# A change to a kernel

A Trainium2 kernel in raw Bass. Each change is traced through the code before it is run; then its result is given, and at the end why.

## The inputs

From the reference program:

~~~python
D_MODEL = 1024
BATCH = 1
SEQ = 1024
DEPTH = 1
DEC_BATCH = 8
DEC_SEQ = 4
PAST_LEN = 4096
PAGE_SIZE = 128
POOL_WINDOWS = (2, 4, 8, 16)
N_POOL_GROUPS = len(POOL_WINDOWS)
POOL_WIDTH = D_MODEL // 2
POOL_GROUP = POOL_WIDTH // N_POOL_GROUPS
POOL_HIST = max(POOL_WINDOWS) - 1
ATTN_GROUPS = ((128, 1), (512, 4), (2048, 16))
N_ATTN_GROUPS = len(ATTN_GROUPS)
HEAD_DIM = 64
HEADS_PER_GROUP = D_MODEL // 256
GROUP_WIDTH = HEADS_PER_GROUP * HEAD_DIM
ROPE_THETA = 10000.0
QB = 128
D_FF = 11 * D_MODEL // 4
CONV_W = 3
RMS_EPS = 1e-6
GATE_OFF = POOL_WIDTH + 3 * N_ATTN_GROUPS * GROUP_WIDTH
IN_WIDTH = GATE_OFF + 2 * D_MODEL
kernel_name = 'hybrid_pool_dilated_attn_convffn_step'
_drawn_inputs = setup_inputs
def setup_inputs(seed: int = 0) -> dict:
    key = jax.random.key(seed)
    ks = iter(jax.random.split(key, 32))
    def nrm(shape, scale):
        return scale * jax.random.normal(next(ks), shape, jnp.float32)
    wb = [min(w, PAST_LEN) for w, _ in ATTN_GROUPS]
    kvs = (DEPTH, DEC_BATCH)
    hd = (HEADS_PER_GROUP, HEAD_DIM)
    return {
        'x_prompt': nrm((BATCH, SEQ, D_MODEL), 1.0),
        'x_sample': nrm((DEC_BATCH, DEC_SEQ, D_MODEL), 1.0),
        'state_pool': nrm((DEPTH, DEC_BATCH, POOL_HIST, POOL_WIDTH), 1.0),
        'cache_k_w128': nrm(kvs + (wb[0],) + hd, 1.0),
        'cache_v_w128': nrm(kvs + (wb[0],) + hd, 1.0),
        'cache_k_w512': nrm(kvs + (wb[1],) + hd, 1.0),
        'cache_v_w512': nrm(kvs + (wb[1],) + hd, 1.0),
        'cache_k_w2048': nrm(kvs + (wb[2],) + hd, 1.0),
        'cache_v_w2048': nrm(kvs + (wb[2],) + hd, 1.0),
        'state_ffn_conv': nrm((DEPTH, DEC_BATCH, CONV_W - 1, 2 * D_FF), 1.0),
        'norm_mix_pre': 1.0 + nrm((DEPTH, D_MODEL), 0.05),
        'norm_mix_post': 1.0 + nrm((DEPTH, D_MODEL), 0.05),
        'norm_ffn_pre': 1.0 + nrm((DEPTH, D_MODEL), 0.05),
        'norm_ffn_post': 1.0 + nrm((DEPTH, D_MODEL), 0.05),
        'w_in': nrm((DEPTH, D_MODEL, IN_WIDTH), D_MODEL ** -0.5),
        'b_gate': nrm((DEPTH, 2 * D_MODEL), 0.1),
        'pool_w': nrm((DEPTH, N_POOL_GROUPS, POOL_GROUP, POOL_GROUP), POOL_GROUP ** -0.5),
        'pool_scale': 1.0 + nrm((DEPTH, POOL_WIDTH), 0.1),
        'w_branch_pool': nrm((DEPTH, POOL_WIDTH, D_MODEL), POOL_WIDTH ** -0.5),
        'w_branch_attn': nrm((DEPTH, GROUP_WIDTH, D_MODEL), GROUP_WIDTH ** -0.5),
        'w_out': nrm((DEPTH, D_MODEL, D_MODEL), D_MODEL ** -0.5),
        'ffn_w_up': nrm((DEPTH, D_MODEL, 2 * D_FF), D_MODEL ** -0.5),
        'ffn_conv_w': nrm((DEPTH, CONV_W, 2 * D_FF), CONV_W ** -0.5),
        'ffn_conv_b': nrm((DEPTH, 2 * D_FF), 0.02),
        'ffn_w_down': nrm((DEPTH, D_FF, D_MODEL), D_FF ** -0.5),
    }
def setup_inputs(seed=0):
    import zlib
    import numpy as np
    out = dict(_drawn_inputs(seed))
    spreads = {}
    factors = {'ffn_conv_b': 3.542}
    for name, (base, spread) in spreads.items():
        noise = np.random.default_rng([zlib.crc32(name.encode()), seed]).standard_normal(out[name].shape)
        drawn = base * np.exp(spread * noise) if base else spread * noise
        out[name] = __import__('jax').numpy.asarray(drawn.astype(out[name].dtype))
    for name, factor in factors.items():
        out[name] = (out[name] * factor).astype(out[name].dtype)
    return out
~~~

## The kernel

This version passes the check below. Parts that the changes do not touch are left out, as marked.

~~~python
from contextlib import ExitStack
import numpy as np
import concourse.bass as bass
from concourse import mybir
F32 = mybir.dt.float32
F32R = mybir.dt.float32r
ALU = mybir.AluOpType
ACT = mybir.ActivationFunctionType
AX_X = mybir.AxisListType.X
P = 128
D = 1024
KC = D // P
TP = 1024
NB, NT = 8, 4
TS = NB * NT
T = TP + TS
PAST = 4096
NH, DH = 4, 64
GW = NH * DH
# ... lines 20 to 22 left out
QKV = 3 * GW
POOLS = (2, 4, 8, 16)
PW = 512
# ... lines 26 to 28 left out
FC = F // P
SCALE = DH ** -0.5
EPS = 1e-6
NTILE = 9
LAST = T - P
OWN = P - TS
# ... lines 35 to 61 left out
def build(nc, io):
    ctx = ExitStack()
    with ctx:
# ... lines 65 to 67 left out
        def at(offset):
            place = [base + offset]
            def sb(name, shape, dt=F32):
                t = nc.alloc_sbuf_tensor_at(name, shape, dt, offset=place[0])
                place[0] += -(-4 * int(np.prod(shape[1:])) // 64) * 64
                assert place[0] <= nc.sbuf_usable_end, name
                return t
            sb.end = lambda: place[0] - base
            return sb
        sb = at(0)
# ... lines 78 to 83 left out
        eps = sb("eps", [P, 1])
# ... lines 85 to 87 left out
        ss = sb("ss", [P, 2, NTILE])
        rms = sb("rms", [P, 2, NTILE])
        rstd = sb("rstd", [P, 2, NTILE])
# ... lines 91 to 105 left out
        hT_hi = sb("hT_hi", [P, KC, T], F32R)
        hT_lo = sb("hT_lo", [P, KC, T], F32R)
        V = sb.end()
        sb = at(V)
        xnat = sb("xnat", [P, NTILE, D])
        X_END = sb.end()
        hn = [sb(f"hn{s}", [P, D]) for s in range(2)]
        gb = sb("gb", [P, D])
        junk = sb("junk", [P, D])
# ... lines 115 to 117 left out
        sb = at(V)
# ... lines 119 to 126 left out
        sb = at(N_END)
# ... lines 128 to 130 left out
        sb = at(V)
# ... lines 132 to 145 left out
        sb = at(SAMPLES)
# ... lines 147 to 149 left out
        Y = X_END
        sb = at(Y)
        poolT_hi = sb("poolT_hi", [P, 4, T], F32R)
        poolT_lo = sb("poolT_lo", [P, 4, T], F32R)
# ... lines 154 to 156 left out
        sb = at(Y)
        sga = sb("sga", [P, KC, T])
        assert SAMPLES >= Z
        EW = 16 + TP + NB * 20
        sb = at(V)
# ... lines 162 to 172 left out
        assert sb.end() <= Y
        sb = at(V)
# ... lines 175 to 178 left out
        an = sb("an", [P, NTILE - 1, GW])
# ... lines 180 to 184 left out
        assert sb.end() <= Y
        sb = at(V)
        attnT_hi = sb("attnT_hi", [P, 2, T], F32R)
        attnT_lo = sb("attnT_lo", [P, 2, T], F32R)
        wo_stage = [sb(f"wo_stage{k}", [P, D]) for k in range(4)]
        assert sb.end() <= Y
        sb = at(Y)
        mg_hi = [sb(f"mg_hi{s}", [P, KC, P], F32R) for s in range(2)]
        mg_lo = [sb(f"mg_lo{s}", [P, KC, P], F32R) for s in range(2)]
# ... lines 194 to 207 stand in the diff
        cacc = [[sb(f"cacc{s}{j}", [P, T]) for j in range(3)] for s in range(2)]
        cgel = sb("cgel", [P, T])
        cact = [sb(f"cact{s}", [P, T]) for s in range(2)]
        chist = sb("chist", [P, 2, P])
        ctail = [sb(f"ctail{s}", [P, 2 + 2 * NB]) for s in range(2)]
        cnat = sb("cnat", [2 + 2 * NB, 2, P])
        sb = at(HT)
        wd_stage = [sb(f"wd_stage{s}", [P, D]) for s in range(2)]
        wd_hi = [sb(f"wd_hi{s}", [P, D], F32R) for s in range(2)]
        wd_lo = [sb(f"wd_lo{s}", [P, D], F32R) for s in range(2)]
# ... lines 218 to 220 left out
        gfin = sb("gfin", [P, D])
        fjunk = sb("fjunk", [P, D])
        ytmp = [sb(f"ytmp{s}", [P, D]) for s in range(2)]
        assert sb.end() <= V
        PS = ctx.enter_context(nc.psum_tensor("PS", [P, 8, 512], F32))
        zs = nc.dram_tensor("zs", (NG, T, QKV), F32, kind="Internal").ap()
        os_ = nc.dram_tensor("os", (NG, TP, OW), F32, kind="Internal").ap()
# ... lines 228 to 241 left out
        def rows_of(dram, g, i, u):
# ... lines 243 to 245 left out
            if g == 1:
                v = dram[1, 0:TP].rearrange("(n p r) c -> n r p c", p=P, r=4)
# ... lines 248 to 257 left out
        eps_set = sem("eps_set")
        par_turned = sem("par_turned")
        par_done = sem("par_done")
        x_in = [sem(f"x_in{n}") for n in range(3)]
        gain_in = sem("gain_in")
        ss_done = sem("ss_done")
        rms_done = [sem(f"rms_done{n}") for n in range(2)]
        rstd_done = [sem(f"rstd_done{n}") for n in range(2)]
        hn_ready = [sem(f"hn_ready{n}") for n in range(2)]
        ht_turned = [sem(f"ht_turned{n}") for n in range(2)]
        ht_hi = [sem(f"ht_hi{n}") for n in range(2)]
        ht_done = [sem(f"ht_done{n}") for n in range(2)]
# ... lines 270 to 308 left out
        p_out_lo = sem("p_out_lo")
        pw_split = sem("pw_split")
        p_nat = sem("p_nat")
        sig_done = sem("sig_done")
        merge_done = sem("merge_done")
# ... lines 314 to 345 left out
        o_x2 = sem("o_x2")
# ... lines 347 to 371 left out
        PAIR_GP, PAIR_GA, PAIR_BA, PAIR_UP = 2, 10, 14, 15
# ... lines 373 to 377 left out
        def _(sp):
            def load_x(sems, waits=None):
                sp.dma_start(xnat[:, 0:4, :], xp[0:512].rearrange("(n p) d -> p n d", p=P)).then_inc(sems[0], 16)
                sp.dma_start(xnat[:, 4:8, :], xp[512:1024].rearrange("(n p) d -> p n d", p=P)).then_inc(sems[1], 16)
                sp.dma_start(xnat[0:OWN, 8, :], xp[LAST:TP]).then_inc(sems[2], 16)
                sp.dma_start(xnat[OWN:P, 8, :], xs).then_inc(sems[2], 16)
            load_x(x_in)
            sp.dma_start(gb[:, :], io["norm_mix_pre"][0].partition_broadcast(P)).then_inc(gain_in, 16)
# ... lines 386 to 396 left out
            def load_qw_group(g):
                c0 = g * QKV + PW
# ... lines 399 to 414 left out
            with sp.Fori(0, 2) as i:
                for m, (u, g) in enumerate(UNITS):
                    sp.wait_ge(a_pv, i * NU + (m + (4 if g == 2 else 1)))
                    for part, rows in rows_of(zs, g, i, u):
                        sp.dma_start(qkv[g][u % SLOTS[g]][part, :], rows).then_inc(qkv_in[g][u % SLOTS[g]], 16)
# ... lines 420 to 446 left out
            def load_gated(c):
                q = c * 2 + 2 * (PAIR_GP - GATE // P)
# ... lines 449 to 457 left out
            sp.wait_ge(p_out_lo, 4)
            sp.wait_ge(p_nat, 1)
            load_rows(0)
            with sp.Fori(GATE // P + 1, GATE // P + KC) as c:
                load_gated(c)
                load_rows(c - GATE // P)
            with sp.Fori((GATE + D) // (2 * P), (GATE + 2 * D) // (2 * P)) as c:
                q = c * 2 + 2 * (PAIR_GA - (GATE + D) // (2 * P))
# ... lines 466 to 477 left out
                if k >= 4:
                    sp.wait_ge(wo_lo_done, k - 3)
                sp.dma_start(wo_stage[k % 4][:, :], w_out[:, k, :]).then_inc(qw_in[k % 4], 16)
            sp.wait_ge(wo_lo_done, KC)
# ... lines 482 to 488 stand in the diff
                q = f * 2 + 2 * PAIR_UP
                load_tw(q, 0, w_up[:, :, bass.ds(f * P, P)], KC)
                load_tw(q + 1, 1, w_up[:, :, bass.ds(f * P + F, P)], KC)
            def load_history(f):
# ... lines 493 to 499 left out
            with sp.Fori(0, NB) as b:
# ... lines 501 to 506 left out
            with sp.Fori(2 * NB, FC - 1) as f:
# ... lines 508 to 511 left out
            sp.dma_start(gfin[:, :], io["norm_ffn_post"][0].partition_broadcast(P)).then_inc(gain_in, 16)
            for s in range(2):
                sp.wait_ge(act_out[s], 16 * FC // 2)
            for G in range(3):
                c0 = 3 * P * G
                wide = min(3 * P, T - c0)
                with sp.Fori(0, FC // 2) as i:
                    for s in range(2):
# ... lines 520 to 523 left out
                        sp.dma_start(as_stage[s][:, 0:wide], acts[bass.ds(f * P, P), c0:c0 + wide]).then_inc(wd_in[s], 16)
# ... lines 525 to 530 left out
        def _(pool):
            pool.memset(eps[:, :], EPS).then_inc(eps_set, 1)
            def store_qkv(g):
                for n in range(NTILE):
                    part = slice(OWN, P) if n == 8 else slice(0, P)
                    rows = slice(TP, T) if n == 8 else slice(n * P, n * P + P)
                    pool.wait_ge(rope_done, g * 9 + (n + 1 + 3))
                    pool.dma_start(zs[bass.ds(g, 1), rows, 0:2 * GW].rearrange("a p c -> (a p) c"),
                                   zr[n % 3][part, :]).then_inc(zr_out[n % 3], 16)
                for n in range(NTILE):
                    part = slice(OWN, P) if n == 8 else slice(0, P)
                    rows = slice(TP, T) if n == 8 else slice(n * P, n * P + P)
                    pool.wait_ge(vr_ready, g * 9 + (n + 1 + 3))
                    pool.dma_start(zs[bass.ds(g, 1), rows, 2 * GW:QKV].rearrange("a p c -> (a p) c"),
                                   vr[n % 3][part, :]).then_inc(vr_out[n % 3], 16)
# ... lines 546 to 552 left out
            with pool.Fori(0, 2) as i:
                for m in range(NU + 3):
                    if m < NU:
# ... lines 556 to 558 left out
                        pool.tensor_tensor(qb[s][:, :, :], k, qb[s][:, :, :], ALU.mult).then_inc(s_prod, 1)
                    if m >= 3:
                        u, g = UNITS[m - 3]
                        pool.wait_ge(a_out, i * NU + (m - 2 + 3))
                        for part, rows in rows_of(os_, g, i, u):
                            pool.dma_start(rows, ost[g][u % 2][part, :]).then_inc(ost_out[g][u % 2], 16)
            def state(dst, src):
                pool.dma_start(dst, src).then_inc(state_out, 16)
            for g, (w, _) in enumerate(WINDOWS):
                keep = min(w, TP)
                for a, name in ((1, "k"), (2, "v")):
                    state(outs[name, g, "p"][0], zs[g, TP - keep:TP, a * GW:(a + 1) * GW])
                    state(outs[name, g, "s"][:, w - NT:w, :],
                          zs[g, TP:T, a * GW:(a + 1) * GW].rearrange("(b t) c -> b t c", t=NT))
# ... lines 573 to 578 left out
            pool.wait_ge(ht_done[1], 9 + 2)
            pool.memset(chist[:, :, :], 0.0).then_inc(chist_clear, 1)
            with pool.Fori(0, FC // 2) as i:
# ... lines 582 to 591 left out
            for n in range(NTILE):
                pool.wait_ge(y_ready, n + 1)
                dst, part = (ys, slice(OWN, P)) if n == 8 else (yp[n * P:n * P + P], slice(0, P))
                pool.dma_start(dst, ytmp[n % 2][part, :]).then_inc(y_out[n % 2], 16)
        @block.tensor
        def _(pe):
            def credit(s, n):
                pe.nop().then_inc(s, n)
            for s in ht_turned:
# ... lines 601 to 604 left out
            credit(o_mm, 2)
            credit(wd_used, 2)
            def turn_tiles(u, tiles):
                def tile(n, s):
# ... lines 609 to 615 stand in the diff
                    for s in range(2):
                        tile(i * 2 + s, s)
                tile(8, 0)
            pe.wait_ge(const_in, 16 * 10)
            pe.transpose(PS[:, 6, 0:NPAR_A], par_a[:, :], ident[0:NPAR_A, 0:NPAR_A])
            pe.transpose(PS[:, 6, NPAR_A:NPAR_A + NPAR_B], par_b[:, :], ident[0:NPAR_B, 0:NPAR_B]).then_inc(par_turned, 1)
            turn_tiles(0, hn)
            def project(g, w_hi, w_lo, width, first, bank, free, done):
                for n in range(NTILE):
                    t0 = LAST if n == 8 else n * P
                    pe.wait_ge(free, g * 9 + (n + 1))
                    for k in range(KC):
                        if n == 0:
                            pe.wait_ge(qw_lo, g * 16 + (first + k + 1 + 4))
                        for j, (x, w) in enumerate(((hT_hi, w_hi), (hT_hi, w_lo), (hT_lo, w_hi))):
                            last = pe.matmul(PS[:, bank + n % 3, 0:width], x[:, k, t0:t0 + P], w[:, k, :],
                                             start=(k == 0 and j == 0), stop=(k == KC - 1 and j == 2))
                    last.then_inc(done, 1)
            pe.wait_ge(ht_done[0], 9 + 2)
            with pe.Fori(0, NG) as g:
# ... lines 636 to 690 left out
            def channels(pair, s, kc, x_hi, x_lo, free, copied):
                pe.wait_ge(tw_lo_done, pair * 2 + (s + 1 + 2))
                pe.wait_ge(free, copied)
                for k in range(kc):
                    for j, (w, x) in enumerate(((tw_hi, x_hi), (tw_hi, x_lo), (tw_lo, x_hi))):
                        for b in range(NBLK):
                            last = pe.matmul(PS[:, 3 * s + b, 0:BW], w[s][:, k, :], x[:, k, b * BW:(b + 1) * BW],
                                             start=(k == 0 and j == 0), stop=(k == kc - 1 and j == 2))
                last.then_inc(tp_done[s], 1)
# ... lines 700 to 711 left out
            channels(0, 0, KC, hT_hi, hT_lo, p_out_lo, 0)
# ... lines 713 to 717 left out
            channels(0, 1, KC, hT_hi, hT_lo, p_out_lo, 0)
# ... lines 719 to 721 left out
            last.then_inc(s_turned, 1)
            pe.wait_ge(pw_split, 2)
            map_pooled(0)
            channels(1, 0, KC, hT_hi, hT_lo, p_out_lo, 1)
# ... lines 726 to 739 stand in the diff
                        if g == 0:
                            rows = sPT[:, 0, :].rearrange("p (b t h) -> p b t h", t=NT, h=NH)[:, bass.ds(j, 1), :, h]
                            out = PS[0:DH, 6, 0:P].rearrange("p (b t h) -> p b t h", t=NT, h=NH)[:, bass.ds(j, 1), :, h]
                            last = pe.matmul(out.rearrange("p b t -> p (b t)"), vt[0][:, 0, h * DH:(h + 1) * DH],
                                             rows.rearrange("p b t -> p (b t)"), start=True, stop=True)
                            continue
                        for t in range(NT):
                            r = j * (NT * NH) + (t * NH + h)
# ... lines 748 to 754 stand in the diff
                for x in range(2):
                    for c in range(2):
                        last = pe.transpose(PS[:, 7, (2 * x + c) * P:(2 * x + c + 1) * P],
                                            an[:, 2 * i + x, c * P:(c + 1) * P], ident[:, :])
                last.then_inc(c_turned, 1)
            def attn_gates(i):
                channels(i + PAIR_GA, 0, KC, hT_hi, hT_lo, sig_done, i + (KC + 1))
                turn_attn(i)
                channels(i + PAIR_GA, 1, KC, hT_hi, hT_lo, sga_done, i + 1)
            pe.wait_ge(merge_done, KC + 1)
# ... lines 765 to 776 left out
            pe.wait_ge(sig_done, KC + 4 + 1)
            pe.wait_ge(sga_done, 4 + 1)
            for j in range(KC):
                s, bank = j // 4, 3 * (j % 2)
# ... lines 781 to 783 left out
                for k in range(2):
                    for n, (w, x) in enumerate(((tw_hi, attnT_hi), (tw_hi, attnT_lo), (tw_lo, attnT_hi))):
                        for b in range(NBLK):
                            last = pe.matmul(PS[:, bank + b, 0:BW], w[s][:, 4 * k + j % 4, :], x[:, k, b * BW:(b + 1) * BW],
# ... lines 788 to 792 left out
            pe.wait_ge(merge_done, 2 * KC + 1)
            def out_tile(n, s, first=False):
                pe.wait_ge(mg_done, n + 1)
                pe.wait_ge(o_x2, n + 1)
# ... lines 797 to 808 left out
            pe.wait_ge(o_x2, 9 + 2)
            turn_tiles(1, hn2)
            pe.wait_ge(ht_done[1], 9 + 2)
# ... lines 812 to 829 left out
            with pe.Fori(2, FC) as f:
# ... lines 831 to 835 left out
            for G in range(3):
                tiles = [(3 * G + x, (3 * G + x) % 4, x * P if 3 * G + x < 8 else LAST - 6 * P) for x in range(3)]
                def chunk(i, s, first, last):
                    q = i * 2 + (G * FC + s)
                    pe.wait_ge(wd_lo_done, q + 1 + 2)
                    for n, pair, t0 in tiles:
                        if first and n >= 4:
                            pe.wait_ge(f_free, n - 3)
                        for j, (x, w) in enumerate(((as_hi, wd_hi), (as_hi, wd_lo), (as_lo, wd_hi))):
                            for b in range(2):
                                mm = pe.matmul(PS[:, 2 * pair + b, :], x[s][:, t0:t0 + P], w[s][:, b * 512:(b + 1) * 512],
# ... lines 847 to 851 left out
                with pe.Fori(0, FC // 2 - 1) as i:
# ... lines 853 to 856 left out
        def _(act):
            def credit(s, n):
                act.nop().then_inc(s, n)
            credit(ss_done, 1)
            credit(sig_done, 1)
# ... lines 862 to 864 left out
            credit(a_qkT, 2)
            credit(a_exp, 2)
            credit(a_pT_lo, 1)
            def split_turned(u, tiles=None):
# ... lines 869 to 875 stand in the diff
                        n = i * 2 + s
                        tile(n, s, n * P, 0)
                tile(8, 0, TP, OWN)
# ... lines 879 to 896 stand in the diff
                act.wait_ge(qw_in[k % 4], g * 64 + 16 * (2 * part + k // 4 + 1))
                if k == 0:
                    act.wait_ge(used, g * 9 + part)
                act.activation(dst[:, k, :], qw_stage[k % 4][:, 0:width], ACT.Copy).then_inc(qw_hi, 1)
            def project(g, more):
                for n in range(NTILE):
# ... lines 903 to 907 left out
                for n in range(NTILE):
# ... lines 909 to 918 left out
            with act.Fori(0, NG - 1) as g:
# ... lines 920 to 926 left out
            def exps(i, m):
                u, g = UNITS[m]
                lo = blocks_of(u, g)[0][1] * P
                act.wait_ge(a_negm, i * NU + (m + 1))
                for h in range(NH):
                    last = act.activation(Pm[m % 2][:, h, lo:2 * P], Sm[m % 2][:, h, lo:2 * P], ACT.Exp,
                                          bias=negm[m % 2][:, h:h + 1], scale=SCALE,
                                          accum_out=ost[g][u % 2][:, GW + NH + h:GW + NH + h + 1])
# ... lines 935 to 950 left out
            def split_tw(pair, s, kc):
                act.wait_ge(tw_in[s], pair * 16 + 16)
                act.wait_ge(tp_done[s], pair)
                act.activation(tw_hi[s][:, 0:kc, :], tw_stage[s][:, 0:kc, :], ACT.Copy).then_inc(tw_hi_done, 1)
# ... lines 955 to 969 left out
            def pool_scaled(m):
                act.wait_ge(p_mm, m + 1)
                act.activation(poolT_hi[:, m, :], PS[:, 3 * (m % 2):3 * (m % 2) + 3, 0:BW], ACT.Copy,
                               scale=pscale[:, m:m + 1]).then_inc(p_out_hi, 1)
# ... lines 974 to 979 left out
            act.activation(P_[:, :], S_[:, :], ACT.Exp, bias=snm[:, 0:1], scale=SCALE, accum_out=sden[:, 0:1]).then_inc(s_exp, 1)
# ... lines 981 to 992 left out
            def gate(j, last):
                nxt = (PAIR_GA, KC) if last else (j + (PAIR_GP + 1), 4)
                split_tw(nxt[0], 0, KC)
                act.wait_ge(tp_done[0], j + (PAIR_GP + 1))
                act.wait_ge(merge_done, j + 1)
                act.activation(sg[:, :], PS[:, 0:3, 0:BW], ACT.Sigmoid, bias=bgate[:, bass.ds(j, 1)]).then_inc(sig_done, 1)
                split_tw(nxt[0], 1, nxt[1])
                act.wait_ge(c_diff, j + 1)
                act.activation(ce[:, :, :], cd[:, :, :], ACT.Exp, scale=SCALE).then_inc(c_exp, 1)
# ... lines 1002 to 1004 left out
            def attn_gates(i, last):
                for a, done in enumerate((sig_done, sga_done)):
                    split_tw(i + (PAIR_GA + 1), a, KC)
                    act.wait_ge(tp_done[a], i + (PAIR_GA + 1))
                    act.activation(sga[:, bass.ds(i * 2 + a, 1), :].rearrange("p a (b t) -> p (a b) t", b=NBLK),
                                   PS[:, 3 * a:3 * a + 3, 0:BW], ACT.Sigmoid,
                                   bias=bgate[:, bass.ds(i * 2 + (a + KC), 1)]).then_inc(done, 1)
# ... lines 1012 to 1016 left out
            act.wait_ge(merge_done, KC + 1)
            act.wait_ge(s_pv, NG * NB + 3)
            act.wait_ge(c_done, 8 + 1)
            with act.Fori(0, 3) as i:
# ... lines 1021 to 1023 left out
            act.activation(attnT_hi[:, :, TP:T], PS[:, 7, 0:2 * TS].rearrange("p (c t) -> p c t", c=2), ACT.Copy).then_inc(c_hi, 1)
# ... lines 1025 to 1027 left out
            act.wait_ge(merge_done, 2 * KC + 1)
            def split_merged(n, s, t0):
                act.wait_ge(o_mm, n + 1)
                act.activation(mg_hi[s][:, :, :], merged[:, :, bass.ds(t0, P)], ACT.Copy).then_inc(mg_hi_done, 1)
            def post_norm(n, s):
                act.wait_ge(o_mm, n + 1 + 2)
                act.wait_ge(ss_done, n + 9 + 1)
                act.activation(pjunk[:, :], PS[:, 2 * s:2 * s + 2, :].rearrange("p b n -> p (b n)"), ACT.Square,
                               accum_out=pss[:, 0, bass.ds(n, 1)]).then_inc(o_ss, 1)
                act.wait_ge(o_ss, n + 1)
                act.activation(prms[:, 0, bass.ds(n, 1)], pss[:, 0, bass.ds(n, 1)], ACT.Sqrt, bias=eps[:, 0:1],
                               scale=1.0 / D).then_inc(o_rms, 1)
                act.wait_ge(o_x2, n + 1 + 2)
                act.activation(pjunk[:, :], xnat[:, bass.ds(n, 1), :].rearrange("p a d -> p (a d)"), ACT.Square,
                               accum_out=ss[:, 1, bass.ds(n, 1)]).then_inc(ss_done, 1)
            split_merged(0, 0, 0)
            with act.Fori(0, 3) as i:
                split_merged(i * 2 + 1, 1, (i * 2 + 1) * P)
# ... lines 1046 to 1060 stand in the diff
                for a in range(2):
                    if not last:
                        split_tw(f + (PAIR_UP + 1), a, KC)
                    act.wait_ge(tp_done[a], f + (PAIR_UP + 1))
                    act.wait_ge(conv_done[a], f)
                    act.wait_ge(ctail_t, f)
                    act.activation(cext[a][:, 2:2 + 2 * BW], PS[:, 3 * a:3 * a + 2, 0:BW], ACT.Copy)
                    act.activation(cext[a][:, 2 + 2 * BW:2 + TP], PS[:, 3 * a + 2, 0:BW - TS], ACT.Copy)
                    act.activation(cext[a][:, 2 + TP:CW_].rearrange("p (b t) -> p b t", t=6)[:, :, 2:6],
# ... lines 1070 to 1074 left out
                    act.activation(cacc[a][0][:, :], PS[:, 3 * a:3 * a + 3, 0:BW], ACT.Identity,
                                   scale=taps[2][:, bass.ds(f + a * FC, 1)], bias=cb[:, bass.ds(f + a * FC, 1)])\
# ... lines 1077 to 1085 left out
            with act.Fori(1, FC - 1) as f:
# ... lines 1087 to 1096 left out
            for G in range(3):
                with act.Fori(1, FC // 2) as i:
# ... lines 1099 to 1103 left out
                for x in range(3):
# ... lines 1105 to 1110 left out
                    act.activation(fjunk[:, :], PS[:, 2 * pair:2 * pair + 2, :].rearrange("p b n -> p (b n)"), ACT.Square,
                                   accum_out=pss[:, 1, n:n + 1]).then_inc(o_ss, 1)
                    act.wait_ge(o_ss, 9 + n + 1)
                    act.activation(prms[:, 1, n:n + 1], pss[:, 1, n:n + 1], ACT.Sqrt, bias=eps[:, 0:1],
                                   scale=1.0 / D).then_inc(o_rms, 1)
        @block.vector
        def _(dve):
            def credit(s, n):
                dve.nop().then_inc(s, n)
            credit(ht_done[0], 2)
            credit(ht_done[1], 2)
# ... lines 1122 to 1125 left out
            credit(tw_lo_done, 2)
            credit(c_lo, 1)
            credit(s_sum, 2)
            credit(merge_done, 1)
# ... lines 1130 to 1160 stand in the diff
                dve.tensor_tensor(lo[:, k, :], qw_stage[k % 4][:, 0:width], hi[:, k, :].bitcast(F32),
                                  ALU.subtract).then_inc(qw_lo, 1)
            def project(g, more):
                for n in range(NTILE):
# ... lines 1165 to 1169 left out
                    dve.tensor_tensor(rt1[:, :].rearrange("p (h c) -> p h c", c=32),
                                      z[:, :].rearrange("p (h c) -> p h c", c=32),
                                      rope[:, n:n + 1, 0:32].to_broadcast([P, 16, 32]), ALU.mult).then_inc(rope_part, 1)
                    halves = z[:, :].rearrange("p (h a c) -> p h a c", a=2, c=32)
                    rot = rt2[:, :].rearrange("p (h a c) -> p h a c", a=2, c=32)
                    for a in range(2):
                        dve.tensor_tensor(rot[:, :, a, :], halves[:, :, 1 - a, :],
                                          rope[:, n:n + 1, 32 + 32 * a:64 + 32 * a].to_broadcast([P, 8, 32]),
                                          ALU.mult).then_inc(rope_part, 1)
# ... lines 1179 to 1189 left out
            with dve.Fori(0, NG - 1) as g:
# ... lines 1191 to 1252 left out
            def low_tw(pair, s, kc):
                dve.wait_ge(tw_hi_done, pair * 2 + (s + 1))
                dve.tensor_tensor(tw_lo[s][:, 0:kc, :], tw_stage[s][:, 0:kc, :], tw_hi[s][:, 0:kc, :].bitcast(F32),
                                  ALU.subtract).then_inc(tw_lo_done, 1)
# ... lines 1257 to 1262 left out
            dve.tensor_tensor(pw_lo[:, :, :], pw_stage[:, :, :], pw_hi[:, :, :].bitcast(F32), ALU.subtract).then_inc(pw_split, 1)
            dve.memset(pext[:, 0:16], 0.0).then_inc(p_step, 1)
            dve.memset(pext[:, 16 + TP:EW].rearrange("p (b t) -> p b t", t=20)[:, :, 0:1], 0.0).then_inc(p_step, 1)
# ... lines 1266 to 1270 left out
            def pool_tile(m):
# ... lines 1272 to 1283 left out
                dve.scalar_tensor_tensor(zp[:, TP:T].rearrange("p (b t) -> p b t", t=NT), tail[0], 1.0 / w, tail[1],
                                         ALU.mult, ALU.subtract).then_inc(p_zp, 1)
                dve.wait_ge(p_hi, m + 1)
                dve.tensor_tensor(zp_lo[:, :], zp[:, :], zp_hi[:, :].bitcast(F32), ALU.subtract).then_inc(p_lo, 1)
            def pool_scaled(m):
                dve.wait_ge(p_out_hi, m + 1)
                dve.scalar_tensor_tensor(poolT_lo[:, m, :].rearrange("p (b t) -> p b t", b=NBLK),
                                         PS[:, 3 * (m % 2):3 * (m % 2) + 3, 0:BW], pscale[:, m:m + 1],
                                         poolT_hi[:, m, :].rearrange("p (b t) -> p b t", b=NBLK).bitcast(F32),
                                         ALU.mult, ALU.subtract).then_inc(p_out_lo, 1)
# ... lines 1294 to 1307 left out
            dve.tensor_scalar(snm[:, :], smx[:, :], -SCALE, None, ALU.mult).then_inc(s_negm, 1)
# ... lines 1309 to 1321 left out
            def gated(j, last):
# ... lines 1323 to 1325 left out
                dve.wait_ge(sig_done, j + 1 + 1)
                dve.wait_ge(tp_done[1], j + (PAIR_GP + 1))
                dve.tensor_tensor(merged[:, bass.ds(j, 1), :].rearrange("p a (b t) -> p (a b) t", b=NBLK), PS[:, 3:6, 0:BW],
                                  sg[:, :].rearrange("p (b t) -> p b t", b=NBLK), ALU.mult).then_inc(merge_done, 1)
            NSTEP = 10
            def combine(n):
# ... lines 1332 to 1348 left out
                for g in range(NG):
                    part = dve.tensor_tensor(cnum[:, g, :].rearrange("p (h d) -> p h d", d=DH),
# ... lines 1351 to 1366 left out
            def low_attn(i):
                low_tw(i + (PAIR_GA + 1), 0, KC)
                dve.wait_ge(c_hi, i + 1)
                lo, hi = (x[:, :, bass.ds(i * (2 * P), 2 * P)].rearrange("p c (x t) -> p c x t", x=2)
                          for x in (attnT_lo, attnT_hi))
                dve.tensor_tensor(lo, PS[:, 7, :].rearrange("p (x c t) -> p c x t", x=2, c=2), hi.bitcast(F32),
                                  ALU.subtract).then_inc(c_lo, 1)
                low_tw(i + (PAIR_GA + 1), 1, KC)
            with dve.Fori(0, 3) as i:
# ... lines 1376 to 1378 left out
            dve.tensor_scalar(oacc[:, :], oacc[:, :], srd[:, 0:1], None, ALU.mult).then_inc(s_oT, 1)
            low_attn(3)
            dve.wait_ge(c_hi, 4 + 1)
            dve.tensor_tensor(attnT_lo[:, :, TP:T], PS[:, 7, 0:2 * TS].rearrange("p (c t) -> p c t", c=2),
                              attnT_hi[:, :, TP:T].bitcast(F32), ALU.subtract).then_inc(c_lo, 1)
            dve.wait_ge(sig_done, KC + 4 + 1)
            dve.wait_ge(sga_done, 4 + 1)
            def add_gated(j):
                dve.wait_ge(ba_used, j + 1)
                dve.tensor_tensor(merged[:, j, :], merged[:, j, :], sga[:, j, :], ALU.add).then_inc(merge_done, 1)
            for j in range(KC):
# ... lines 1390 to 1394 left out
                dve.tensor_tensor(g, PS[:, 3 * (j % 2):3 * (j % 2) + 3, 0:BW], g, ALU.mult).then_inc(ba_used, 1)
# ... lines 1396 to 1398 left out
                dve.tensor_tensor(wo_lo[:, j, :], wo_stage[j % 4][:, :], wo_hi[:, j, :].bitcast(F32), ALU.subtract)\
                   .then_inc(wo_lo_done, 1)
            add_gated(KC - 1)
            dve.wait_ge(merge_done, 2 * KC + 1)
            def low_merged(n, s, t0):
                dve.wait_ge(mg_hi_done, n + 1)
                dve.tensor_tensor(mg_lo[s][:, :, :], merged[:, :, bass.ds(t0, P)], mg_hi[s][:, :, :].bitcast(F32),
                                  ALU.subtract).then_inc(mg_done, 1)
            def residual(n, s):
                dve.wait_ge(o_rms, n + 1)
                dve.reciprocal(prstd[:, 0, bass.ds(n, 1)], prms[:, 0, bass.ds(n, 1)]).then_inc(o_step, 1)
                dve.wait_ge(o_step, n * 2 + 1)
                dve.wait_ge(o_x2, n + 2)
                row = xnat[:, bass.ds(n, 1), :].rearrange("p a d -> p (a d)")
                dve.scalar_tensor_tensor(ptmp[:, :], PS[:, 2 * s:2 * s + 2, :].rearrange("p b n -> p (b n)"),
                                         prstd[:, 0, bass.ds(n, 1)], gpost[:, :], ALU.mult, ALU.mult).then_inc(o_step, 1)
                dve.wait_ge(o_step, n * 2 + 2)
                dve.tensor_tensor(row, row, ptmp[:, :], ALU.add).then_inc(o_x2, 1)
            low_merged(0, 0, 0)
            dve.wait_ge(gain_in, 32)
            dve.wait_ge(x_in[0], 32)
            dve.wait_ge(x_in[1], 32)
            dve.wait_ge(x_in[2], 64)
            with dve.Fori(0, 3) as i:
                low_merged(i * 2 + 1, 1, (i * 2 + 1) * P)
# ... lines 1424 to 1437 stand in the diff
            def samples(x, width):
                return x.rearrange("p (b t) -> p b t", t=width)
            def conv(f, last):
                for a in range(2):
                    if not last:
                        low_tw(f + (PAIR_UP + 1), a, KC)
                    e, acc = cext[a], cacc[a]
                    if a == 0:
                        dve.wait_ge(chist_t, f + 1)
                        for x in range(2):
                            edge = dve.tensor_copy(samples(cext[x][:, 2 + TP:CW_], 6)[:, :, 0:2],
# ... lines 1449 to 1454 left out
                    for j, (tap, lag) in enumerate(((1, 1), (0, 0))):
                        w = taps[tap][:, bass.ds(f + a * FC, 1)]
                        dve.scalar_tensor_tensor(acc[j + 1][:, 0:TP], e[:, lag:lag + TP], w, acc[j][:, 0:TP], ALU.mult, ALU.add)
                        ins = dve.scalar_tensor_tensor(samples(acc[j + 1][:, TP:T], NT), samples(e[:, 2 + TP:CW_], 6)[:, :, lag:lag + NT],
                                                       w, samples(acc[j][:, TP:T], NT), ALU.mult, ALU.add)
# ... lines 1460 to 1464 left out
            def up(i, s, last=False):
# ... lines 1466 to 1470 left out
                dve.tensor_tensor(cact[s][:, :], cgel[:, :], cacc[1][2][:, :], ALU.mult).then_inc(act_ready, 1)
            up(0, 0)
            up(0, 1)
            with dve.Fori(1, FC // 2 - 1) as i:
# ... lines 1475 to 1478 left out
            dve.wait_ge(gain_in, 64)
            def low_down(G, q, s):
# ... lines 1481 to 1483 left out
                dve.tensor_tensor(as_lo[s][:, 0:wide], as_stage[s][:, 0:wide], as_hi[s][:, 0:wide].bitcast(F32),
                                  ALU.subtract).then_inc(wd_lo_done, 1)
            for s in range(2):
                low_down(0, s, s)
            for G in range(3):
# ... lines 1489 to 1494 left out
                for x in range(3):
# ... lines 1496 to 1498 left out
                    dve.reciprocal(prstd[:, 1, n:n + 1], prms[:, 1, n:n + 1]).then_inc(f_step, 1)
                    dve.wait_ge(f_step, n + 1)
                    dve.wait_ge(y_out[n % 2], 16 * (n // 2))
                    dve.scalar_tensor_tensor(ytmp[n % 2][:, :], PS[:, 2 * pair:2 * pair + 2, :].rearrange("p b n -> p (b n)"),
                                             prstd[:, 1, n:n + 1], gfin[:, :], ALU.mult, ALU.mult).then_inc(f_free, 1)
                    dve.wait_ge(f_free, n + 1)
                    dve.tensor_tensor(ytmp[n % 2][:, :], ytmp[n % 2][:, :], xnat[:, n, :], ALU.add).then_inc(y_ready, 1)
# ... lines 1506 to 1521 left out
~~~

## The check

Each version is built for the chip and then run in the instruction-level simulator with its race detector on. The run must end, and the outputs must be finite and agree with the reference within bounds. A version can fail by a data race, a semaphore race, a deadlock, NaN or inf, wrong values, a read of memory that it has not written, or a refusal by the build. The simulator fills memory that was never written with NaN and refuses most reads of bytes that still belong to an earlier tile.

## Change 1, to the kernel above

~~~diff
--- before.py
+++ after.py
@@ -194,14 +194,13 @@
         gpost = sb("gpost", [P, D])
         pjunk = sb("pjunk", [P, D])
         ptmp = sb("ptmp", [P, D])
+        gb2 = sb("gb2", [P, D])
         assert sb.end() <= Z
         sb = at(HT)
         wo_hi = sb("wo_hi", [P, KC, D], F32R)
         wo_lo = sb("wo_lo", [P, KC, D], F32R)
         assert sb.end() <= V
-        sb = at(Y)
-        hn2 = [sb(f"hn2{s}", [P, D]) for s in range(2)]
-        gb2 = sb("gb2", [P, D])
+        hn2 = [at(Y + 4 * D * (1 + 2 * s))(f"hn2{s}", [P, D]) for s in range(2)]
         CW_ = 2 + TP + NB * 6
         sb = at(Y)
         cext = [sb(f"cext{s}", [P, CW_]) for s in range(2)]
@@ -482,7 +481,6 @@
             sp.wait_ge(merge_done, 2 * KC + 1)
             load_x(x_in)
             sp.dma_start(gpost[:, :], io["norm_mix_post"][0].partition_broadcast(P)).then_inc(gain_in, 16)
-            sp.wait_ge(o_x2, 9 + 2)
             sp.dma_start(gb2[:, :], io["norm_ffn_pre"][0].partition_broadcast(P)).then_inc(gain_in, 16)
             ch = io["state_ffn_conv"][0].rearrange("b i (a f p) -> (b i) f a p", a=2, p=P)
             def load_up(f):
@@ -609,7 +607,7 @@
                     pe.wait_ge(hn_ready[u], n + 1)
                     pe.wait_ge(ht_done[u], n + 1)
                     for c in range(KC):
-                        last = pe.transpose(PS[:, 2 * s + c // 4, (c % 4) * P:(c % 4 + 1) * P],
+                        last = pe.transpose(PS[:, 4 * u + 2 * s + c // 4, (c % 4) * P:(c % 4 + 1) * P],
                                             tiles[s][:, c * P:(c + 1) * P], ident[:, :])
                     last.then_inc(ht_turned[u], 1)
                 with pe.Fori(0, 4) as i:
@@ -726,14 +724,15 @@
             map_pooled(1)
             channels(1, 1, KC, hT_hi, hT_lo, p_out_lo, 2)
             map_pooled(2)
+            pe.wait_ge(p_out_lo, 3)
+            channels(PAIR_GP, 0, KC, hT_hi, hT_lo, sig_done, 1)
             map_pooled(3)
             pe.wait_ge(s_pT_out, 1)
             for m in range(4):
                 last = pe.transpose(PS[0:HIST + TS, 7, m * P:(m + 1) * P], ptail[:, m, :], ident[:, :])
             last.then_inc(pool_hist_t, 1)
             pe.wait_ge(p_out_lo, 4)
-            with pe.Fori(0, KC) as j:
-                channels(j + PAIR_GP, 0, KC, hT_hi, hT_lo, sig_done, j + 1)
+            def weigh_cached(j):
                 for g in range(NG):
                     pe.wait_ge(sv_in[g], j * 16 + 16)
                     for h in range(NH):
@@ -748,7 +747,12 @@
                             last = pe.matmul(PS[0:DH, 6, bass.ds(r + g * P, 1)], vt[g][:, t, h * DH:(h + 1) * DH],
                                              sPT[:, g, bass.ds(r, 1)], start=True, stop=True)
                     last.then_inc(s_pv, 1)
+            channels(PAIR_GP, 1, 4, poolT_hi, poolT_lo, merge_done, 1)
+            weigh_cached(0)
+            with pe.Fori(1, KC) as j:
+                channels(j + PAIR_GP, 0, KC, hT_hi, hT_lo, sig_done, j + 1)
                 channels(j + PAIR_GP, 1, 4, poolT_hi, poolT_lo, merge_done, j + 1)
+                weigh_cached(j)
             def turn_attn(i):
                 pe.wait_ge(c_done, 2 * i + 2 + 1)
                 pe.wait_ge(c_lo, i + 1)
@@ -869,7 +873,7 @@
                 def tile(n, s, t0, c0):
                     act.wait_ge(ht_turned[u], n + 1 + 2)
                     act.activation(hT_hi[:, :, bass.ds(t0, P - c0)],
-                                   PS[:, 2 * s:2 * s + 2, :].rearrange("p b (c t) -> p (b c) t", t=P)[:, :, c0:P],
+                                   PS[:, 4 * u + 2 * s:4 * u + 2 * s + 2, :].rearrange("p b (c t) -> p (b c) t", t=P)[:, :, c0:P],
                                    ACT.Copy).then_inc(ht_hi[u], 1)
                 with act.Fori(0, 4) as i:
                     for s in range(2):
@@ -879,18 +883,15 @@
             act.wait_ge(par_turned, 1)
             act.activation(cols[:, :], PS[:, 6, 0:NPAR_A + NPAR_B], ACT.Copy).then_inc(par_done, 1)
             act.wait_ge(par_done, 1)
-            for lo, hi, landed, count_ in ((0, 4, x_in[0], 16), (4, 8, x_in[1], 16)):
+            act.wait_ge(eps_set, 1)
+            for lo, hi, landed, count_ in ((0, 4, x_in[0], 16), (4, 8, x_in[1], 16), (8, 9, x_in[2], 32)):
                 act.wait_ge(landed, count_)
-                with act.Fori(lo, hi) as n:
+                for n in range(lo, hi):
                     act.wait_ge(ss_done, n + 1)
-                    act.activation(junk[:, :], xnat[:, bass.ds(n, 1), :].rearrange("p a d -> p (a d)"), ACT.Square,
-                                   accum_out=ss[:, 0, bass.ds(n, 1)]).then_inc(ss_done, 1)
-            act.wait_ge(x_in[2], 32)
-            act.wait_ge(ss_done, 8 + 1)
-            act.activation(junk[:, :], xnat[:, 8, :], ACT.Square, accum_out=ss[:, 0, 8:9]).then_inc(ss_done, 1)
-            act.wait_ge(ss_done, 9 + 1)
-            act.wait_ge(eps_set, 1)
-            act.activation(rms[:, 0, :], ss[:, 0, :], ACT.Sqrt, bias=eps[:, 0:1], scale=1.0 / D).then_inc(rms_done[0], 1)
+                    act.activation(junk[:, :], xnat[:, n, :], ACT.Square, accum_out=ss[:, 0, n:n + 1]).then_inc(ss_done, 1)
+                act.wait_ge(ss_done, hi + 1)
+                act.activation(rms[:, 0, lo:hi], ss[:, 0, lo:hi], ACT.Sqrt, bias=eps[:, 0:1], scale=1.0 / D)\
+                   .then_inc(rms_done[0], 1)
             split_turned(0)
             def split_qw(g, k, part):
                 width, dst, used = ((2 * GW, wqk_hi, qk_done), (GW, wv_hi, v_done))[part]
@@ -1046,15 +1047,17 @@
                 post_norm(i * 2, 0)
                 split_merged(i * 2 + 2, 0, (i * 2 + 2) * P)
                 post_norm(i * 2 + 1, 1)
+            split_tw(PAIR_UP, 0, KC)
+            split_tw(PAIR_UP, 1, KC)
             split_merged(7, 1, 7 * P)
             post_norm(6, 0)
             split_merged(8, 0, LAST)
             post_norm(7, 1)
+            act.wait_ge(ss_done, 17 + 1)
+            act.activation(rms[:, 1, 0:8], ss[:, 1, 0:8], ACT.Sqrt, bias=eps[:, 0:1], scale=1.0 / D).then_inc(rms_done[1], 1)
             post_norm(8, 0)
             act.wait_ge(ss_done, 18 + 1)
-            act.activation(rms[:, 1, :], ss[:, 1, :], ACT.Sqrt, bias=eps[:, 0:1], scale=1.0 / D).then_inc(rms_done[1], 1)
-            split_tw(PAIR_UP, 0, KC)
-            split_tw(PAIR_UP, 1, KC)
+            act.activation(rms[:, 1, 8:9], ss[:, 1, 8:9], ACT.Sqrt, bias=eps[:, 0:1], scale=1.0 / D).then_inc(rms_done[1], 1)
             split_turned(1)
             act.wait_ge(ht_done[1], 9 + 2)
             def up(f, last):
@@ -1130,31 +1133,33 @@
             credit(c_done, 1)
             credit(o_x2, 2)
             credit(wd_lo_done, 2)
-            def scale_and_split(u, tiles, gain):
-                dve.wait_ge(rms_done[u], 1)
-                dve.reciprocal(rstd[:, u, :], rms[:, u, :]).then_inc(rstd_done[u], 1)
-                dve.wait_ge(rstd_done[u], 1)
-                dve.wait_ge(gain_in, 32 * u + 16)
-                def scale(n, s):
-                    dve.wait_ge(ht_turned[u], n + 1)
-                    dve.scalar_tensor_tensor(tiles[s][:, :], xnat[:, bass.ds(n, 1), :].rearrange("p a d -> p (a d)"),
-                                             rstd[:, u, bass.ds(n, 1)], gain[:, :], ALU.mult, ALU.mult)\
-                       .then_inc(hn_ready[u], 1)
-                def low(n, s, t0, c0):
-                    dve.wait_ge(ht_hi[u], n + 1)
-                    hi = hT_hi[:, :, bass.ds(t0, P - c0)].bitcast(F32)
-                    dve.tensor_tensor(hT_lo[:, :, bass.ds(t0, P - c0)],
-                                      PS[:, 2 * s:2 * s + 2, :].rearrange("p b (c t) -> p (b c) t", t=P)[:, :, c0:P],
-                                      hi, ALU.subtract).then_inc(ht_done[u], 1)
-                scale(0, 0)
-                with dve.Fori(0, 4) as i:
-                    n = i * 2
-                    scale(n + 1, 1)
-                    low(n, 0, n * P, 0)
-                    scale(n + 2, 0)
-                    low(n + 1, 1, n * P + P, 0)
-                low(8, 0, TP, OWN)
-            scale_and_split(0, hn, gb)
+            def reciprocals(u, part, lo, hi):
+                dve.wait_ge(rms_done[u], part)
+                dve.reciprocal(rstd[:, u, lo:hi], rms[:, u, lo:hi]).then_inc(rstd_done[u], 1)
+                dve.wait_ge(rstd_done[u], part)
+            def scale(u, n, tiles, gain):
+                dve.wait_ge(ht_turned[u], n + 1)
+                dve.scalar_tensor_tensor(tiles[n % 2][:, :], xnat[:, n, :], rstd[:, u, n:n + 1], gain[:, :],
+                                         ALU.mult, ALU.mult).then_inc(hn_ready[u], 1)
+            def low(u, n):
+                t0, c0 = (TP, OWN) if n == 8 else (n * P, 0)
+                dve.wait_ge(ht_hi[u], n + 1)
+                bank = 4 * u + 2 * (n % 2)
+                dve.tensor_tensor(hT_lo[:, :, t0:t0 + P - c0],
+                                  PS[:, bank:bank + 2, :].rearrange("p b (c t) -> p (b c) t", t=P)[:, :, c0:P],
+                                  hT_hi[:, :, t0:t0 + P - c0].bitcast(F32), ALU.subtract).then_inc(ht_done[u], 1)
+            reciprocals(0, 1, 0, 4)
+            dve.wait_ge(gain_in, 16)
+            scale(0, 0, hn, gb)
+            scale(0, 1, hn, gb)
+            for n in range(NTILE):
+                low(0, n)
+                if n == 1:
+                    reciprocals(0, 2, 4, 8)
+                if n == 5:
+                    reciprocals(0, 3, 8, 9)
+                if n + 2 < NTILE:
+                    scale(0, n + 2, hn, gb)
             def low_qw(g, k, part):
                 width, hi, lo = ((2 * GW, wqk_hi, wqk_lo), (GW, wv_hi, wv_lo))[part]
                 dve.wait_ge(qw_hi, g * 16 + (8 * part + k + 1))
@@ -1424,14 +1429,23 @@
                 residual(i * 2, 0)
                 low_merged(i * 2 + 2, 0, (i * 2 + 2) * P)
                 residual(i * 2 + 1, 1)
+            low_tw(PAIR_UP, 0, KC)
+            low_tw(PAIR_UP, 1, KC)
             low_merged(7, 1, 7 * P)
             residual(6, 0)
             low_merged(8, 0, LAST)
             residual(7, 1)
+            reciprocals(1, 1, 0, 8)
+            dve.wait_ge(gain_in, 48)
+            scale(1, 0, hn2, gb2)
+            scale(1, 1, hn2, gb2)
             residual(8, 0)
-            low_tw(PAIR_UP, 0, KC)
-            low_tw(PAIR_UP, 1, KC)
-            scale_and_split(1, hn2, gb2)
+            for n in range(NTILE):
+                low(1, n)
+                if n == 5:
+                    reciprocals(1, 2, 8, 9)
+                if n + 2 < NTILE:
+                    scale(1, n + 2, hn2, gb2)
             dve.wait_ge(ht_done[1], 9 + 2)
             for a in range(2):
                 dve.memset(cext[a][:, 0:2], 0.0)
~~~

### Trace

1. The hunks, in order:
- Allocation: `gb2` moves behind `ptmp`. `hn2[s]` moves to `Y + 4096*(1+2s)`.
- SP: `sp.wait_ge(o_x2, 9 + 2)` between the `gpost` and `gb2` loads goes. Both use `gain_in`.
- PE `turn_tiles` and ACT `split_turned`: banks become `4*u + 2*s`.
- PE pooled/gate part: `channels(PAIR_GP, 0, ...)` moves before `map_pooled(3)`. `weigh_cached` follows each second `channels`.
- ACT: three partial Sqrt operations on `rms[:, 0]`, increments on `rms_done[0]`.
- ACT output part: `split_tw(PAIR_UP, ...)` moves earlier; Sqrt splits into tiles 0-7 and tile 8.
- DVE: `scale_and_split` becomes `reciprocals`, `scale`, `low`, unrolled.
- DVE output part: `low_tw(PAIR_UP, ...)` moves earlier; two `scale(1, ...)` precede `residual(8, 0)`.

2. Addresses. Each `mg` buffer is 8*128*4 = 4096 bytes: mg_hi0 at Y, mg_hi1 at Y+4096, mg_lo0 at Y+8192, mg_lo1 at Y+12288. So hn20 lies on mg_hi1 and hn21 on mg_lo1. Does tile 8 still read them when the first scales write? Tile 8 uses slot 0. Slot 1 was last used by tile 7, and `residual(7, 1)` waits `o_rms` 8, which follows `post_norm(7)` and its `act.wait_ge(o_mm, n + 1 + 2)`. The matmuls of tile 7 are therefore finished. `gb2` occupies Y+28672 to Y+32768, and the retained `assert sb.end() <= Z` bounds it; Z's value is left out. Its old contents, `sga`, are last read before `merge_done` reaches 2*KC+1, for which SP waits. This closes.

3. Later overlays: `cext` is written after ACT's `act.wait_ge(ht_done[1], 9 + 2)` and DVE's `dve.wait_ge(ht_done[1], 9 + 2)`, so the hn2 reads and earlier DVE gb2 reads are over. `chist` is cleared by Pool after the same count. The waits in `load_history` are left out.

4. First norm on ACT. With one `ss_done` credit, squares for n=0..3 bring it to 5, and `act.wait_ge(ss_done, hi + 1)` is 5 for hi=4, 9 for hi=8 and 10 for hi=9. The Sqrt reads only finished columns. `eps_set` is awaited before. `rms_done[0]` becomes 1, 2, 3, all from ACT in order.

5. First norm on DVE. `reciprocals(0, 1, 0, 4)` permits scales 0-3. After low(1) part 2 arrives, then scale 3; scale 4 comes after low(2). Part 3 follows low(5), and scale 8 comes after low(6). Each `scale(n)` waits `ht_turned` n+1, with two credits meaning transpose n-2 is complete, so hn slot n%2 is free. PE waits `ht_done` n+1, also with two credits, so the bank pair is free. `low` waits ACT's `ht_hi`, so ACT and DVE do not read the same banks together. Tile 8 takes s=0 on all three engines. This closes without a cycle.

6. Gate start on PE. `map_pooled(2)` uses banks 0-2, and the added `pe.wait_ge(p_out_lo, 3)` follows DVE's read of them; pair 2 slot 0 then writes banks 0-2 while `map_pooled(3)` uses 3-5. `channels` also needs `tw_lo_done` 2*2+0+1+2 = 7. Does that split precede `pool_scaled(3)` on ACT and DVE? If not, PE would wait in a circle, but those lines are left out. The second `channels` runs after `p_out_lo` 4, so banks 3-5 and `poolT` are ready. `weigh_cached` keeps its `sv_in` wait and one increment per call and group; it runs for j=0, then 1 to 7.

7. Early `split_tw(PAIR_UP)` waits for `tw_in`. With the `o_x2` wait gone, SP can reach these loads before tile 8 finishes, so the removal serves this move. Before it, ACT's `post_norm(5)` needs `o_x2` 8, produced by `residual(5)`, which stands before DVE's `low_tw`. No cycle appears in the printed lines.

8. Second norm. `ss_done` is 10 after the first norm, 18 after tile 7 and 19 after tile 8, agreeing with waits 17+1 and 18+1. `rms_done[1]` is 1, then 2. `scale(1, 0)` and `scale(1, 1)` use rows whose residuals are complete through `post_norm(7)`. PE waits `o_x2` 11 before transposing; banks 4-7 are disjoint from tile 8's banks 0-1. `hT` overlays wo only after that, since ACT waits for the transposes.

9. Now `gain_in`. Its increments are `gb` to 16, `gpost` 16, `gb2` 16, and later `gfin` 16. The first is known complete, through `dve.wait_ge(gain_in, 16)`. The new SP sequence is:
`sp.dma_start(gpost[:, :], ...).then_inc(gain_in, 16)`
`sp.dma_start(gb2[:, :], ...).then_inc(gain_in, 16)`
with nothing between. DVE then executes `dve.wait_ge(gain_in, 32)` and `residual` reads `gpost`. Does 32 mean that gpost landed?

10. Before the change it did: SP issued gb2 only at `o_x2` 11, reached by DVE's residuals, which run after the wait for 32. That removed wait kept the second DMA out of flight. Now both may be in flight, and the value can go from 16 to 32 through gb2's increments, or a mixture of both. The Trainium skill's page "DMA: Bandwidth & Descriptors" states that completion is not FIFO per issuing engine, and warns that two DMAs in flight sharing one semaphore can satisfy an earlier count before the earlier data lands. Common issue from SP therefore does not close this.

11. Could another wait order them? The three `x_in` waits concern other semaphores, and finishing those loads says nothing about gpost. The later wait for 48 requires both and is sound, but it stands after `residual(7, 1)`. All earlier residuals have passed with only 32. `x_in[2]`, which also has two DMAs in flight, is awaited at its full 64 and is sound.

12. The printed lines leave one clear fault: the wait for 32 can be met by different increments. The possible stale read of `gpost` is its consequence and is met after that wait, so a semaphore race ranks above a data race. The hidden split order of step 6 is an unproved deadlock risk. The forecast is a semaphore race on `gain_in`.

Verdict before the run: it fails with a semaphore race (chance of passing: 10 in 100).

### Result

The version failed with a semaphore race.

~~~text
SemaphoreRace: DVE (I-7693) waits for semaphore $107 gain_in >= 32, which can be met by SP (I-911) (incremented it to 32) and also by SP (I-912) (incremented it to 48): on hardware the wait may pass after either.
~~~

## Trying a fix

Steps 9 to 12 found this fault. The `gpost` load (I-911, to 32) and the `gb2` load (I-912, to 48) share `gain_in`, and DVE's I-7693 waits for only 32. The repair needs a wait that counts both loads, or an order between their increments; waiting for 48 keeps SP's loads unheld.

~~~diff
--- before.py
+++ after.py
@@ -1421,5 +1421,5 @@
                 dve.tensor_tensor(row, row, ptmp[:, :], ALU.add).then_inc(o_x2, 1)
             low_merged(0, 0, 0)
-            dve.wait_ge(gain_in, 32)
+            dve.wait_ge(gain_in, 48)
             dve.wait_ge(x_in[0], 32)
             dve.wait_ge(x_in[1], 32)
~~~

The count 48 is 16 each from `gb`, `gpost` and `gb2`, so no subset satisfies the wait. Both loads are issued without waiting for a residual, so no cycle forms. `gfin` is issued only after the `act_out` waits, which follow the FFN work. The later wait for 48 becomes redundant. The remaining risk is a hidden fault in left-out waits, such as `load_history`, which the removed `o_x2` wait may have ordered; the reported wait stands late, so the gate part has likely run. Chance of passing: 85 in 100.

The patched version passed the check.

The run confirms that 48 cures the race in the simulator; it was not run on a chip. The early `residual` calls now wait for `gb2` too, an overlap given up. One sentence of the try is false: the line `sp.dma_start(gfin[:, :], ...)` stands before the `act_out` waits, after the loop `with sp.Fori(2 * NB, FC - 1) as f:`. What holds `gfin` behind DVE's wait rests on left-out lines; the run reports no race from it. The try's list of repairs is also too narrow: a semaphore of its own for `gb2`, or `gb2`'s increments ordered after DVE's wait, would serve as well. Its remarks on `load_history` and on the gate part guess at left-out lines or run order.

## Why change 1 failed

The deciding rule is that, between DMAs that increment one semaphore, an increment which a wait did not count is harmless only if it is ordered after the wait, or after the increments that the wait counted. The Trainium skill's page "DMA: Bandwidth & Descriptors" gives the reason: completion is not FIFO per issuing engine. Before the change, `sp.wait_ge(o_x2, 9 + 2)` put `gb2`'s increments after DVE's wait. A chip would be exposed too: `residual` could multiply by `gpost` bytes still holding old contents (not run).

The trace in hindsight. Steps 9 and 10 decided it, and step 11 rightly found that the later wait for 48 came too late, after `residual(7, 1)`. Step 6 left open a circle through `pool_scaled(3)` on unprinted lines; the patched version keeps that PE order and passes, so no such deadlock occurs in the simulator. The same pass supports the closings on `hn2` overlays, PSUM banks and the early `split_tw`, though it proves nothing about a chip.

To carry over. When a change removes a wait between two DMA loads that increment one semaphore, recheck every wait on an intermediate count. Each increment that it does not count must be ordered after the wait or after the increments that it counts; otherwise raise the count to include that load, or give the load its own semaphore.
